# A change to a kernel

A Trainium2 kernel in raw Bass for eight cores. Each change is traced through the code before it is run; then its result is given, and at the end why.

## The reference

~~~python
import math
import jax, jax.numpy as jnp
from jax import lax
import numpy as np
D_MODEL = 1024
BATCH = 1
SEQ = 16384
DEPTH = 1
DEC_BATCH = 2
DEC_SEQ = 8192
PAST_LEN = 128
N_GROUPS = 3
WINDOWS = (128, 512, 2048)
DILATIONS = (1, 4, 16)
HEADS_PER_GROUP = 8
HEAD_DIM = 64
ATTN_WIDTH = HEADS_PER_GROUP * HEAD_DIM
QKV_WIDTH = N_GROUPS * ATTN_WIDTH
CONV_WIDTH = 512
CONV_K = 3
N_BRANCH = 2
IN_WIDTH = 3 * QKV_WIDTH + ATTN_WIDTH + 4 * CONV_WIDTH + N_BRANCH * D_MODEL
RMS_EPS = 1e-6
NEG_BIG = -1e30
kernel_name = "hybrid_dilated_attn_shortconv_encoder"
def _alibi_slopes():
    n = N_GROUPS * HEADS_PER_GROUP
    s = 2.0 ** (-8.0 * np.arange(1, n + 1) / n)
    return jnp.asarray(s.astype(np.float32).reshape(N_GROUPS, HEADS_PER_GROUP))
def _split_points():
    sizes = [QKV_WIDTH, QKV_WIDTH, QKV_WIDTH, ATTN_WIDTH,
             CONV_WIDTH, CONV_WIDTH, CONV_WIDTH, CONV_WIDTH, N_BRANCH * D_MODEL]
    return [int(v) for v in np.cumsum(sizes)[:-1]]
def _rmsnorm(x, g):
    xf = x.astype(jnp.float32)
    y = xf * lax.rsqrt(jnp.mean(xf * xf, axis=-1, keepdims=True) + RMS_EPS) * g.astype(jnp.float32)
    return y.astype(x.dtype)
def _dilated_band_attention(q, k, v, dil, radius, slopes):
    B, S, H, Dh = q.shape
    L = S // dil
    blk = radius
    nb = -(-L // blk)
    Lp = nb * blk
    def to_res(t):
        return t.reshape(B, L, dil, H, Dh).transpose(0, 2, 1, 3, 4)
    qr, kr, vr = to_res(q), to_res(k), to_res(v)
    qb = jnp.pad(qr, ((0, 0), (0, 0), (0, Lp - L), (0, 0), (0, 0))).reshape(B, dil, nb, blk, H, Dh)
    def key_windows(t):
        tp = jnp.pad(t, ((0, 0), (0, 0), (blk, blk + Lp - L), (0, 0), (0, 0)))
        tb = tp.reshape(B, dil, nb + 2, blk, H, Dh)
        return jnp.concatenate([tb[:, :, :-2], tb[:, :, 1:-1], tb[:, :, 2:]], axis=3)
    kw, vw = key_windows(kr), key_windows(vr)
    s = jnp.einsum('brnqhd,brnkhd->brhnqk', qb, kw,
                   preferred_element_type=jnp.float32) * (1.0 / math.sqrt(Dh))
    n_idx = jnp.arange(nb)[:, None, None]
    qpos = n_idx * blk + jnp.arange(blk)[None, :, None]
    kpos = (n_idx - 1) * blk + jnp.arange(3 * blk)[None, None, :]
    rel = jnp.abs(kpos - qpos)
    valid = (rel <= radius) & (kpos >= 0) & (kpos < L)
    dist = (rel * dil).astype(jnp.float32)
    bias = -slopes[:, None, None, None] * dist[None]
    s = jnp.where(valid, s + bias, NEG_BIG)
    m = jnp.max(s, axis=-1, keepdims=True)
    p = jnp.exp(s - m)
    den = jnp.sum(p, axis=-1)
    o = jnp.einsum('brhnqk,brnkhd->brnqhd', p, vw.astype(jnp.float32))
    o = o / jnp.transpose(den, (0, 1, 3, 4, 2))[..., None]
    lse = (m[..., 0] + jnp.log(den)).transpose(0, 1, 3, 4, 2)
    o = o.reshape(B, dil, Lp, H, Dh)[:, :, :L].transpose(0, 2, 1, 3, 4).reshape(B, S, H, Dh)
    lse = lse.reshape(B, dil, Lp, H)[:, :, :L].transpose(0, 2, 1, 3).reshape(B, S, H)
    return o, lse
def _layer(x, norm_g, w_in, b_gate, conv_w, w_attn_out, w_conv_out, w_o):
    B, S, _ = x.shape
    hn = _rmsnorm(x, norm_g)
    proj = jnp.einsum('bsd,de->bse', hn, w_in)
    q, k, v, z_a, hc, gb, gc, z_b, g = jnp.split(proj, _split_points(), axis=-1)
    shp = (B, S, N_GROUPS, HEADS_PER_GROUP, HEAD_DIM)
    q, k, v = q.reshape(shp), k.reshape(shp), v.reshape(shp)
    slopes = _alibi_slopes()
    outs, lses = [], []
    for gi in range(N_GROUPS):
        dil = DILATIONS[gi]
        radius = WINDOWS[gi] // (2 * dil)
        o, l = _dilated_band_attention(q[:, :, gi], k[:, :, gi], v[:, :, gi], dil, radius, slopes[gi])
        outs.append(o)
        lses.append(l)
    wts = jax.nn.softmax(jnp.stack(lses), axis=0)
    attn = jnp.einsum('gbsh,gbshd->bshd', wts, jnp.stack(outs))
    attn = attn.reshape(B, S, ATTN_WIDTH).astype(x.dtype)
    a = jnp.einsum('bsc,cd->bsd', jax.nn.silu(z_a) * attn, w_attn_out)
    u = gc * hc
    up = jnp.pad(u, ((0, 0), (1, 1), (0, 0)))
    conv = conv_w[0] * up[:, :-2] + conv_w[1] * up[:, 1:-1] + conv_w[2] * up[:, 2:]
    c = jnp.einsum('bsc,cd->bsd', jax.nn.silu(z_b) * (gb * conv), w_conv_out)
    gates = jax.nn.sigmoid(g + b_gate)
    g_a, g_c = jnp.split(gates, N_BRANCH, axis=-1)
    merged = g_a * a + g_c * c
    return x + jnp.einsum('bsd,de->bse', merged, w_o)
def setup_inputs(seed: int = 0) -> dict:
    key = jax.random.key(seed)
    ks = jax.random.split(key, 10)
    f32 = jnp.float32
    x_prompt = jax.random.normal(ks[0], (BATCH, SEQ, D_MODEL), f32)
    x_sample = jax.random.normal(ks[1], (DEC_BATCH, DEC_SEQ, D_MODEL), f32)
    norm_g = 1.0 + 0.02 * jax.random.normal(ks[2], (DEPTH, D_MODEL), f32)
    w_in = jax.random.normal(ks[3], (DEPTH, D_MODEL, IN_WIDTH), f32) * D_MODEL ** -0.5
    b_gate = 0.01 * jax.random.normal(ks[4], (DEPTH, N_BRANCH * D_MODEL), f32)
    conv_w = jax.random.normal(ks[5], (DEPTH, CONV_K, CONV_WIDTH), f32) * CONV_K ** -0.5
    w_attn_out = jax.random.normal(ks[6], (DEPTH, ATTN_WIDTH, D_MODEL), f32) * ATTN_WIDTH ** -0.5
    w_conv_out = jax.random.normal(ks[7], (DEPTH, CONV_WIDTH, D_MODEL), f32) * CONV_WIDTH ** -0.5
    w_o = jax.random.normal(ks[8], (DEPTH, D_MODEL, D_MODEL), f32) * D_MODEL ** -0.5
    final_g = 1.0 + 0.02 * jax.random.normal(ks[9], (D_MODEL,), f32)
    return {"x_prompt": x_prompt, "x_sample": x_sample, "norm_g": norm_g, "w_in": w_in,
            "b_gate": b_gate, "conv_w": conv_w, "w_attn_out": w_attn_out,
            "w_conv_out": w_conv_out, "w_o": w_o, "final_g": final_g}
def reference(x_prompt, x_sample, norm_g, w_in, b_gate, conv_w, w_attn_out, w_conv_out, w_o, final_g):
    hp, hs = x_prompt, x_sample
    for l in range(DEPTH):
        hp = _layer(hp, norm_g[l], w_in[l], b_gate[l], conv_w[l], w_attn_out[l], w_conv_out[l], w_o[l])
        hs = _layer(hs, norm_g[l], w_in[l], b_gate[l], conv_w[l], w_attn_out[l], w_conv_out[l], w_o[l])
    y_prompt = _rmsnorm(hp, final_g)
    y_sample = _rmsnorm(hs, final_g)
    return (y_prompt, y_sample)
~~~

## The kernel

This version passes the check below. Parts that the changes do not touch are left out, as marked.

~~~python
import contextlib
import numpy as np
import ml_dtypes
import concourse.bass as bass
import concourse.mybir as mybir
from concourse.bass_utils import run_bass_kernel_spmd
F32 = mybir.dt.float32
BF16 = mybir.dt.bfloat16
AF = mybir.ActivationFunctionType
ALU = mybir.AluOpType
NCORES = 8
D = 1024
INW = 9216
TOK_CORE = 4096
NOWN = 2048
XROWS = 6144
OWN0 = 1024
EPS = 1e-6
DIL = (1, 4, 16)
KTN = (17, 20, 32)
KOV = (1, 4, 16)
VB_T = 192
NT = XROWS // 128
WT = XROWS
X_BYTES = 84224
C_Q, C_K, C_V, C_ZA, C_HC, C_GB, C_GC, C_ZB, C_G = 0, 1536, 3072, 4608, 5120, 5632, 6144, 6656, 7168
CF_HB, CF_CW, CF_FL, CF_BG, CF_MH = 0, 16, 28, 32, 48
def _slopes():
    n = 24
    s = 2.0 ** (-8.0 * np.arange(1, n + 1) / n)
    return s.astype(np.float32).reshape(3, 8)
def _etab():
    sl = _slopes()
    out = np.zeros((24, 128, 256), np.float32)
    off = np.arange(128).astype(np.int64)
    for t, base in enumerate((-64, 64)):
        ad = np.abs((off[:, None] + base) - off[None, :])
        valid = ad <= 64
        for g in range(3):
            for h in range(8):
                e = np.exp((-sl[g, h] * DIL[g]) * ad.astype(np.float32)).astype(np.float32)
                out[g * 8 + h, :, t * 128:(t + 1) * 128] = np.where(valid, e, 0.0)
    return out.astype(ml_dtypes.bfloat16)
def _patterns():
    idx = np.arange(128)
    p = np.zeros((128, 2, 64), np.float32)
    p[:, 0, :] = (idx < 64)[:, None]
    p[:, 1, :] = (idx >= 64)[:, None]
    return p.astype(ml_dtypes.bfloat16).reshape(128, 128)
class View:
    def __init__(self, ap2d):
        self.t = ap2d.tensor
        self.off = ap2d.offset
        self.ps = ap2d.ap[0][0]
        self.base = ap2d
    def ap(self, col, dims, p0=0, npart=128):
        return bass.AP(self.t, self.off + p0 * self.ps + col, [[self.ps, npart]] + [list(d) for d in dims])
    def cols(self, c0, n, p0=0, npart=128):
        return self.ap(c0, [[1, n]], p0, npart)
class Signal:
    def __init__(self, name, step=1):
        self.name, self.step = name, step
        self.total, self.sent, self.at = 0, 0, {}
        self.h = None
    def plan(self, key):
        self.total += self.step
        self.at[key] = self.total
    def done(self, ins, key):
        self.sent += self.step
        assert self.at[key] == self.sent, (self.name, key)
        ins.then_inc(self.h, self.step)
class Lane:
    def __init__(self, eng, own=None):
        self.e, self.own = eng, own
        self.met, self.held, self.n = {}, None, 0
    def wait_ge(self, sig, value):
        if value <= self.met.get(sig.name, 0):
            return
        self.met[sig.name] = value
        if self.held is not None:
            self.e.wait_ge(*self.held)
        self.held = (sig.h, value)
    def do(self, ins):
        if self.held is not None:
            ins._wait_ge(*self.held)
            self.held = None
        return ins
    def start(self):
        if self.held is not None:
            self.e.wait_ge(*self.held)
            self.held = None
        return self.e
    def keep(self, ins):
        self.do(ins).then_inc(self.own.h, 1)
        self.n += 1
    def wait_kept(self):
        self.wait_ge(self.own, self.n)
TILES = [8, 9, 10, 11, 7] + list(range(12, 41)) + list(range(0, 7)) + list(range(41, 48))
UNITS = [(hp, h, g) for hp in range(4) for h in range(2) for g in (2, 1, 0)]
CONV = [(0, 0), (1, 0), (0, 1), (1, 1), (2, 0), (3, 0), (2, 1), (3, 1)]
CONV += [(ct, c) for c in range(2, 8) for ct in range(4)]
ROLES = ("hc", "gc", "zb", "gb")
WBLOCKS = []
# ... lines 104 to 112 left out
def block_of(u, what):
    hp, h, g = UNITS[u]
    return (hp * 2 + h) * 10 + (9 if what == "za" else 3 * (2 - g) + "qkv".index(what))
def stage_a():
    part = lambda k, whats, ts: [("part", k, what, t) for t in ts for what in whats]
    out = [("load", 0), ("gain",)] + [("load", i) for i in range(1, 9)] + [("consts",)]
    out += [("cw", 0, 0), ("stat", 0), ("cw", 0, 1), ("stat", 1), ("cw", 0, 2), ("norm", 0), ("tr", 0), ("ht", 0)]
    out += part(0, ["hc"], [0])
    out += [("stat", 2), ("cw", 0, 3), ("norm", 1), ("tr", 1), ("ht", 1)]
    out += part(0, ["gc"], [0]) + part(0, ["hc", "gc"], [1])
    out += [("stat", 3), ("cw", 1, 0), ("norm", 2), ("tr", 2), ("ht", 2)]
    out += part(0, ["zb"], [0, 1]) + part(0, ROLES[:3], [2])
# ... lines 125 to 142 left out
    stat, norm, moved = 9, 9, []
# ... lines 144 to 162 left out
def pieces(u):
    hp, h, g = UNITS[u]
    nload = KOV[g] if h else 0
    out = [("q", u, c) for c in range(4)]
    if g == 0:
        out += [("k", u, 128 * h + 512 * c, 512) for c in range(4)]
        if not h:
            out.append(("k", u, 2048, 128))
    else:
        out += [("k", u, 512 * c, 512) for c in range(nload // 4, KTN[g] // 4)]
    return out + [("v", u, t0, min(4, KTN[g] - t0)) for t0 in range(nload, KTN[g], 4)]
def start_unit(u):
    return [("ustart", u)], [] if UNITS[u][1] else [("save", u)]
LEAD = 4
def shares(u, n):
    first = 6 if u > 0 and UNITS[u - 1][2] == 0 else (n + 3) // 4
    rest = n - first
    return [first] + [rest * (b + 1) // 3 - rest * b // 3 for b in range(3)]
def stage_b():
    out = []
    taken, issued = [0], [4]
    def ahead(n):
        while issued[0] < min(taken[0] + n, len(WBLOCKS)):
            out.append(("w", issued[0]))
            issued[0] += 1
    def take(u):
        taken[0] += 4 if UNITS[u][2] == 0 else 3
# ... lines 190 to 194 left out
    for u, (hp, h, g) in enumerate(UNITS):
# ... lines 196 to 204 left out
        else:
# ... lines 206 to 208 left out
            work = pieces(u + 1)
        n = shares(u, len(work))
        for b in range(4):
            mine, work = work[:n[b]], work[n[b]:]
            if g == 0:
                mine.append(("za", u, b))
            fin = (u, b - 1) if g == 0 and b else (u - 1, 3) if g == 2 and u and not b else None
            out.append(("s", u, 2 * b))
            if fin and not b:
                out += [("den",) + fin, ("rec",) + fin + (0,), ("rec",) + fin + (1,)]
            out.append(("s", u, 2 * b + 1))
# ... lines 220 to 223 left out
            out += mine[:-1] + [("av", u, 2 * b)]
            if fin and b:
                out.append(("rec",) + fin + (1,))
            out += mine[-1:] + [("av", u, 2 * b + 1)]
            if b == 3:
                out += end
            if g == 0:
                out.append(("thz", u, b))
            if fin and b:
                out.append(("muls",) + fin)
    ahead(8)
    return out
def stage_c():
    last = len(UNITS) - 1
    out = [("den", last, 3), ("rec", last, 3, 0)]
    mm = [0]
    def tick(b0):
        i = mm[0]
        out.append(("out", i, b0))
        mm[0] += 1
        if i:
            out.append(("fin", i - 1))
        if i + 2 < 28:
            out.append(("x3", i + 2))
    for n in range(64):
# ... lines 249 to 254 left out
        if n + LEAD < 64:
            out += [("gate",) + divmod(n + LEAD, 8) + (j,) for j in range(2)]
        if c > 0 and dt % 2 == 1:
            tick(6)
        if dt == 7 and c + 2 < 8:
            out.append(("chunk", c + 2))
        if n == 47:
# ... lines 262 to 266 left out
STAGE_A, STAGE_B, STAGE_C = stage_a(), stage_b(), stage_c()
def x_slot(i):
    return i if i < 8 else 8 + i % 6
def halves(i):
    return [(i, 0), (i, 1)] if i == 31 else [i]
def half_cols(key):
    return (512 * key[1], 512) if isinstance(key, tuple) else (0, 1024)
class Signals:
    def __init__(self):
        self.made = []
        def S(name, step=1):
            self.made.append(Signal(name, step))
            return self.made[-1]
        self.tr = S("s_tr")
        self.cp = S("s_convproj")
        self.pj = S("s_proj")
        self.sc = S("s_scores")
        self.ov = S("s_values")
        self.gt = S("s_gateproj")
        self.br = S("s_branch")
        self.wo = S("s_outproj")
        self.sq = S("s_square")
        self.hta = S("s_hT_act")
        self.hc = S("s_hc")
        self.sz = S("s_silu")
        self.ea = S("s_edge_act")
        self.qk = S("s_qk")
        self.ex = S("s_exp")
        self.va = S("s_v_act")
        self.dn = S("s_den")
        self.th = S("s_tanh_za")
        self.tg = S("s_tanh_gate")
        self.sq2 = S("s_square_out")
        self.cst = S("s_consts")
        self.nm = S("s_norm")
        self.htd = S("s_hT_dve")
        self.u = S("s_u")
        self.gz = S("s_gz")
        self.ed = S("s_edge_dve")
        self.gcs = S("s_gcs")
        self.one = S("s_ones")
        self.vb = S("s_v")
        self.rec = S("s_reciprocal")
        self.mk = S("s_masked")
        self.oacc = S("s_acc_dve")
        self.thz = S("s_silu_za")
        self.gst = S("s_ga")
        self.sg = S("s_gated")
        self.mg = S("s_merged")
        self.xs = S("s_resid")
        self.yn = S("s_y")
        self.rstd = S("s_rstd")
        self.rstd2 = S("s_rstd_out")
        self.act_own, self.dve_own, self.pool_own = S("s_act_own"), S("s_dve_own"), S("s_pool_own")
        many = lambda name, n: [S("%s%d" % (name, i), 16) for i in range(n)]
        self.d_xa, self.d_w, self.d_cw = many("d_xa", 14), many("d_w", 8), many("d_cw", 8)
        self.d_c, self.d_c2, self.d_gb, self.d_fg = S("d_c", 16), S("d_c2", 16), S("d_gb", 16), S("d_fg", 16)
        self.d_gcs, self.d_e = many("d_gcs", 2), many("d_e", 2)
        self.d_kl, self.d_vl, self.d_ks, self.d_vs = many("d_kl", 2), many("d_vl", 2), many("d_ks", 3), many("d_vs", 3)
        self.d_gst = many("d_gst", 2)
        self.d_la, self.d_lc = many("d_la", 2), many("d_lc", 2)
        self.d_wao, self.d_wco, self.d_gx, self.d_wo = S("d_wao", 16), S("d_wco", 16), many("d_gx", 8), many("d_wo", 8)
        self.d_x3, self.d_x3l, self.d_y = many("d_x3", 4), many("d_x3l", 4), many("d_y", 5)
        self.count()
    def count(self):
        self.hT = {}
        self.conv_use, self.piece_use, self.merge_use = [], [], []
        self.step_of = {}
        self.last_piece = {}
        early = [st for st in STAGE_B if st[0] == "gate"]
        for st in STAGE_A + STAGE_B + STAGE_C:
            kind, a = st[0], st[1:]
            if kind == "load":
                self.d_xa[x_slot(a[0])].plan(a[0])
            elif kind == "gain":
# ... lines 342 to 347 left out
            elif kind == "cw":
                n = 4 * a[0] + a[1]
                (self.d_w[n] if n < 8 else self.d_cw[n - 8]).plan(("cw", n))
            elif kind == "stat":
                self.sq.plan(a[0])
                self.rstd.plan(a[0])
# ... lines 354 to 357 left out
            elif kind == "ht":
                sig = self.htd if a[0] < 9 and a[0] % 2 else self.hta
                sig.plan(a[0])
                self.hT[TILES[a[0]]] = (sig, sig.at[a[0]])
            elif kind == "conv1":
                k = a[0]
# ... lines 364 to 424 left out
            elif kind == "muls":
                self.gst.plan(a)
                self.d_gst[(len(self.gst.at) - 1) % 2].plan(a)
            elif kind == "cw1":
                self.d_wao.plan(0)
# ... lines 430 to 437 left out
            elif kind == "chunk":
                self.d_la[a[0] % 2].plan(a[0])
                self.d_lc[a[0] % 2].plan(a[0])
            elif kind == "gate":
                self.gt.plan(a)
                self.tg.plan(a)
                (self.piece_use if st in early else self.merge_use).append(st)
            elif kind == "br":
                self.br.plan(a)
                self.sg.plan(a)
                self.merge_use.append(st)
            elif kind == "merge":
                self.mg.plan(a)
            elif kind == "x3":
                self.x3_signal(a[0]).plan(a[0])
            elif kind == "out":
                self.wo.plan((a[0], 0))
                self.wo.plan((a[0], 1))
                for key in halves(a[0]):
                    self.xs.plan(key)
                    self.sq2.plan(key)
                self.rstd2.plan(a[0])
            elif kind == "fin":
                for key in halves(a[0]):
                    self.yn.plan(key)
                    self.d_y[4 if key == (31, 1) else a[0] % 4].plan(key)
        self.fin_no = {key: n for n, key in enumerate(self.gst.at)}
        self.av_no = {key: n for n, key in enumerate(self.ov.at)}
        self.av_keys = list(self.ov.at)
        self.s_no = {key: n for n, key in enumerate(self.sc.at)}
        self.s_keys = list(self.sc.at)
        self.piece_no = {key: n for n, key in enumerate(self.piece_use)}
        self.conv_no = {key: n for n, key in enumerate(self.conv_use)}
        self.merge_no = {key: n for n, key in enumerate(self.merge_use)}
        self.fin_keys = list(self.gst.at)
    def x3_signal(self, i):
        return self.d_x3l[i - 28] if i >= 28 else self.d_x3[i % 4]
    def conv_read(self, use):
        k, what = use
        sig = {"hc": self.hc, "gc": self.u, "zb": self.sz, "gb": self.gz, "edge": self.ed}[what]
        return sig, sig.at[k]
    def piece_signal(self, use):
        if use[0] == "v":
            return self.va if UNITS[use[1]][2] == 2 else self.vb
        return self.qk
    def piece_read(self, use):
        if use[0] == "za":
            return self.thz, self.thz.at[use[1:]]
        if use[0] == "gate":
            return self.tg, self.tg.at[use[1:]]
        sig = self.piece_signal(use)
        return sig, sig.at[use]
    def merge_read(self, use):
        sig = self.tg if use[0] == "gate" else self.sg
        return sig, sig.at[use[1:]]
def build_program():
    nc = bass.Bass("TRN2", target_bir_lowering=False)
    xw = nc.dram_tensor("xw", [XROWS, D], F32, kind="ExternalInput")
    w_in = nc.dram_tensor("w_in", [INW, D], F32, kind="ExternalInput")
    w_ao = nc.dram_tensor("w_ao", [512, D], F32, kind="ExternalInput")
    w_co = nc.dram_tensor("w_co", [512, D], F32, kind="ExternalInput")
    w_o = nc.dram_tensor("w_o", [D, D], F32, kind="ExternalInput")
    gvec = nc.dram_tensor("gvec", [D], F32, kind="ExternalInput")
    fgvec = nc.dram_tensor("fgvec", [D], F32, kind="ExternalInput")
    cfp_d = nc.dram_tensor("cfp", [128, 32], F32, kind="ExternalInput")
    cbf_d = nc.dram_tensor("cbf", [128, 256], BF16, kind="ExternalInput")
    et_d = nc.dram_tensor("etab", [24 * 128, 256], BF16, kind="ExternalInput")
    y_d = nc.dram_tensor("y", [TOK_CORE, D], F32, kind="ExternalOutput")
    ga_d = nc.dram_tensor("ga_s", [4 * 128, TOK_CORE], BF16)
    gc_d = nc.dram_tensor("gc_s", [4 * 128, TOK_CORE], BF16)
    k_d = [nc.dram_tensor("k_s%d" % g, [128, KOV[g] * 128], BF16) for g in range(3)]
    v_d = [nc.dram_tensor("v_s%d" % g, [128, KOV[g] * VB_T], BF16) for g in range(3)]
    S = Signals()
    with contextlib.ExitStack() as es:
        def sb(name, shape, dt):
            return es.enter_context(nc.sbuf_tensor(name, shape, dt))
# ... lines 514 to 516 left out
        X_t = sb("X", [128, X_BYTES // 2], BF16)
        cf_t = sb("cf", [128, 64], F32)
        stat_t = sb("stat", [128, 32], F32)
        cbf_t = sb("cbfs", [128, 256], BF16)
        patt_t = sb("patt", [128, 128], BF16)
        ps_t = es.enter_context(nc.psum_tensor("ps", [128, 4096], F32))
        for s in S.made:
            s.h = es.enter_context(nc.semaphore(s.name))
        hnT, wbf, etv, cf, stat = View(hnT_t[:]), View(wbf_t[:]), View(et_t[:]), View(cf_t[:]), View(stat_t[:])
        patc, patt, ident = View(cbf_t[:, 0:128]), View(patt_t[:]), View(cbf_t[:, 128:256])
        def xb(boff, nbytes, dt):
            a = X_t[:, boff // 2:(boff + nbytes) // 2]
            return View(a.bitcast(F32) if dt == F32 else a)
        def bank(b, nb=1):
            return View(ps_t[:, 512 * b:512 * (b + nb)])
        def bank_bf(b):
            return View(ps_t[:, 512 * b:512 * (b + 1)].bitcast(BF16))
# ... lines 534 to 536 left out
        U_ = [xb(40960 + 2064 * i, 2064, F32) for i in range(4)]
        GZ_ = [xb(49216 + 2056 * i, 2056, F32) for i in range(4)]
# ... lines 539 to 555 left out
        GA_ = [xb(16384, 4096, BF16), xb(40960, 4096, BF16)]
        GC_ = [xb(20480, 4096, BF16), xb(45056, 4096, BF16)]
# ... lines 558 to 563 left out
        def mrg(m, dt):
            return xb(24576 + (8 * m + dt) * 1024, 1024, BF16).base
        def tg(c, dt, j):
            return tg_[(2 * (8 * c + dt) + j) % 8]
        def conv_cols(k):
            ct, c = CONV[k]
            a0 = 1 if c == 0 else 0
            return ct, c, a0, (513 - a0 if c == 7 else 512 - a0)
        def tiles_of(g, quad, bi):
            if g == 0:
                return 4 * quad + bi, 4 * quad + bi + 1
            if g == 1:
                return 4 * bi + quad, 4 * (bi + 1) + quad
            return 4 * quad + bi, 16 + 4 * quad + bi
        def k_start(g, h):
            return OWN0 + NOWN * h - 64 * DIL[g]
        def spread(g, dst, c, per):
            if g == 0:
                return dst.ap(512 * c, [[1, 512]]), [[1, 512]]
            if g == 1:
                return dst.ap(128 * c, [[512, 4], [1, 128]]) if per else dst.ap(512 * c, [[128, 4], [1, 128]]), [[1, 4], [4, 128]]
            return dst.ap(2048 * (c // 4) + 32 * (c % 4), [[128, 16], [1, 32]]), [[1, 16], [16, 32]]
        def unit_ready(u):
            p = pieces(u)
            return [x for x in p if x[0] != "v"][-1], [x for x in p if x[0] == "v"][-1]
        SA_LAST = {b: S.conv_read([u for n, u in enumerate(S.conv_use) if (n + 1) % 6 == b][-1]) for b in range(6)}
        SA_LAST[6], SA_LAST[7] = S.hT[TILES[46]], S.hT[TILES[47]]
        PB_RING = (0, 1, 7)
        PB_LAST = {b: S.piece_read([u for n, u in enumerate(S.piece_use) if PB_RING[n % 3] == b][-1]) for b in PB_RING}
        LAST_U = len(UNITS) - 1
        def sync_program(e):
            sp = Lane(e)
            for st in STAGE_A + STAGE_B + STAGE_C:
# ... lines 597 to 694 left out
                elif kind == "fin":
                    i = a[0]
                    if i == 30:
                        for s in S.made:
                            if s.step == 16 and s.total and s not in S.d_y:
                                sp.wait_ge(s, s.total)
                    for key in halves(i):
                        c0, n = half_cols(key)
                        sp.wait_ge(S.yn, S.yn.at[key])
                        S.d_y[4 if key == (31, 1) else i % 4].done(sp.start().dma_start(
                            out=bass.AP(y_d, 128 * i * D + c0, [[D, 128], [1, n]]), in_=x3_[i].cols(c0, n)), key)
            for s in S.made:
                if s.step == 16 and s.total:
                    sp.wait_ge(s, s.total)
            sp.start()
        def gpsimd_program(e):
            po = Lane(e, S.pool_own)
            nstat = [0]
            def weights(sig, key, dst, col):
                sig.done(po.start().dma_start(out=dst, in_=bass.AP(w_in, col * D, [[D, 128], [1, D]])), key)
            def inverse_rms(sum_sig, key, out_sig):
                c0 = 3 * (nstat[0] % 8)
                nstat[0] += 1
                po.wait_ge(sum_sig, sum_sig.at[key])
                po.keep(e.tensor_scalar(out=stat.cols(c0 + 1, 1), in0=stat.cols(c0, 1), scalar1=1.0 / D,
                                        scalar2=EPS, op0=ALU.mult, op1=ALU.add))
                po.wait_kept()
                out_sig.done(po.do(e.tensor_tensor(out=stat.cols(c0 + 2, 1), in0=stat.cols(c0 + 1, 1),
                                                   in1=cf.cols(CF_MH, 1), op=ALU.pow)), key)
            po.keep(e.memset(cf.cols(CF_MH, 1), -0.5))
            for st in STAGE_A + STAGE_B + STAGE_C:
                kind, a = st[0], st[1:]
                if kind == "cw":
                    ct, j = a
                    n = 4 * ct + j
                    weights(S.d_w[n] if n < 8 else S.d_cw[n - 8], ("cw", n), cw[n].base,
                            (C_HC, C_GC, C_ZB, C_GB)[j] + ct * 128)
                elif kind == "stat":
                    inverse_rms(S.sq, a[0], S.rstd)
                elif kind == "out" and a[0] < 31:
                    inverse_rms(S.sq2, a[0], S.rstd2)
                elif kind == "out":
                    c0 = 3 * (nstat[0] % 8)
                    po.wait_ge(S.sq2, S.sq2.at[31, 0])
                    po.keep(e.tensor_scalar(out=stat.cols(30, 1), in0=stat.cols(c0, 1), scalar1=1.0 / D,
                                            scalar2=EPS, op0=ALU.mult, op1=ALU.add))
                    po.wait_ge(S.sq2, S.sq2.at[31, 1])
                    po.wait_kept()
                    po.keep(e.tensor_scalar(out=stat.cols(c0 + 1, 1), in0=stat.cols(31, 1), scalar1=1.0 / D,
                                            scalar2=stat.cols(30, 1), op0=ALU.mult, op1=ALU.add))
                    po.wait_kept()
                    S.rstd2.done(po.do(e.tensor_tensor(out=stat.cols(c0 + 2, 1), in0=stat.cols(c0 + 1, 1),
                                                       in1=cf.cols(CF_MH, 1), op=ALU.pow)), 31)
                elif kind == "w":
                    b = a[0]
                    if b < 8:
                        po.wait_ge(S.cp, S.cp.at[S.step_of[b // 4, 7], "edge"])
                    else:
                        po.wait_ge(S.pj, S.pj.at[S.last_piece[b - 8]])
                    weights(S.d_w[b % 8], b, wbf.cols((b % 8) * 1024, 1024), WBLOCKS[b])
                elif kind == "cw1":
                    po.wait_ge(S.ov, S.ov.at[LAST_U - 1, 7])
                    S.d_wao.done(po.start().dma_start(out=wao.ap(0, [[D, 4], [1, D]]),
                                                      in_=bass.AP(w_ao, 0, [[D, 128], [128 * D, 4], [1, D]])), 0)
                    S.d_wco.done(po.start().dma_start(out=wco.ap(0, [[D, 4], [1, D]]),
                                                      in_=bass.AP(w_co, 0, [[D, 128], [128 * D, 4], [1, D]])), 0)
                elif kind == "cw3":
                    po.wait_ge(S.pj, S.pj.at[unit_ready(LAST_U - 3)[1]])
                    for i in range(8):
                        dt, j = 4 + i // 2, i % 2
                        weights(S.d_gx[i], 0, gx_[i].base, C_G + 1024 * j + dt * 128)
                elif kind == "cw2":
                    po.wait_ge(S.gst, S.gst.total)
                    for dt in range(8):
                        S.d_wo[dt].done(po.start().dma_start(out=wo_[dt].base,
                                                             in_=bass.AP(w_o, dt * 128 * D, [[D, 128], [1, D]])), 0)
        def tensor_program(e):
            pe = Lane(e)
            def wait_tokens(t0, n):
                for t in range(t0 // 128, (t0 + n - 1) // 128 + 1):
                    pe.wait_ge(*S.hT[t])
            def project(bk, w, t0, n, c0=0):
                for kt in range(8):
                    ins = pe.do(e.matmul(bank(bk).cols(c0, n), lhsT=w.cols(kt * 128, 128), rhs=hnT.cols(kt * WT + t0, n),
                                         start=(kt == 0), stop=(kt == 7)))
                return ins
            def conv_bank(use):
                n = S.conv_no[use]
                if n >= 6:
                    sig, v = S.conv_read(S.conv_use[n - 6])
                    pe.wait_ge(sig, v)
                return (n + 1) % 6
            def piece_bank(use):
                n = S.piece_no[use]
                b = PB_RING[n % 3]
                sig, v = S.piece_read(S.piece_use[n - 3]) if n >= 3 else SA_LAST[b]
                pe.wait_ge(sig, v)
                return b
            def merge_bank(use):
                n = S.merge_no[use]
                b = n % 6
                if n >= 6:
                    sig, v = S.merge_read(S.merge_use[n - 6])
                elif b in PB_LAST:
                    sig, v = PB_LAST[b]
                else:
                    sig, v = S.ex, S.ex.total
                pe.wait_ge(sig, v)
                return b
            def piece_weights(b):
                pe.wait_ge(S.d_w[b % 8], S.d_w[b % 8].at[b])
                return View(wbf_t[:, (b % 8) * 1024:(b % 8 + 1) * 1024])
            def conv_weights(ct, what):
                n = 4 * ct + ROLES.index(what)
                sig = S.d_w[n] if n < 8 else S.d_cw[n - 8]
                pe.wait_ge(sig, sig.at["cw", n])
                return cw[n]
            def convolution(k, whats):
                ct, c = CONV[k]
                for what in whats:
                    wait_tokens(OWN0 + 512 * c, 512)
                    w = conv_weights(ct, what)
                    S.cp.done(project(conv_bank((k, what)), w, OWN0 + 512 * c, 512), (k, what))
            def transposes(i):
                bk = 6 + i % 2
                if i == 0:
                    pe.wait_ge(S.d_c, 16)
                if i >= 2:
                    pe.wait_ge(*S.hT[TILES[i - 2]])
                pe.wait_ge(S.nm, S.nm.at[i])
                for kt in range(8):
                    ins = pe.do(e.transpose(out=bank_bf(bk).cols(kt * 128, 128), in_=xn_[i % 4].cols(kt * 128, 128),
                                            identity=ident.base))
                S.tr.done(ins, i)
            for st in STAGE_A:
                kind, a = st[0], st[1:]
                if kind == "tr":
                    transposes(a[0])
                elif kind == "part":
                    k, what, t = a
                    ct, c = CONV[k]
# ... lines 836 to 839 left out
                    if t is None or t == 3:
                        S.cp.done(ins, (k, what))
                elif kind == "edge" or kind == "conv2" and a[0] >= 3:
                    k = a[0]
                    ct, c = CONV[k]
# ... lines 845 to 980 left out
        def scalar_program(e):
            ac = Lane(e, S.act_own)
            nstat = [0]
            def square_sum(src, out, sig, key):
                c0 = 3 * (nstat[0] % 8)
                nstat[0] += 1
                sig.done(ac.do(e.activation(out=out, in_=src, func=AF.Square, accum_out=stat.cols(c0, 1))), key)
            def copy(out, in_):
                return ac.do(e.activation(out=out, in_=in_, func=AF.Copy))
# ... lines 990 to 1026 left out
            for st in STAGE_B + STAGE_C:
                kind, a = st[0], st[1:]
                if kind in ("q", "k"):
# ... lines 1030 to 1033 left out
                    if u >= 2:
                        ac.wait_ge(S.sc, S.sc.at[u - 2, 7])
                        hp2, h2, g2 = UNITS[u - 2]
                        if kind == "k" and not h2:
                            ac.wait_ge(S.d_ks[g2], S.d_ks[g2].at[u - 2])
                    elif u == 0:
# ... lines 1040 to 1049 left out
                    S.qk.done(copy(out, bank(b).ap(0, dims)), st)
                elif kind == "v" and UNITS[a[0]][2] == 2:
                    u, t0, n = a
                    b = PB_RING[S.piece_no[st] % 3]
# ... lines 1054 to 1063 left out
                elif kind == "s":
# ... lines 1065 to 1073 left out
                    for hh in range(2):
                        ac.wait_ge(S.sc, S.sc.at[a])
                        S.ex.done(ac.do(e.activation(out=prv.cols(hh * 512, 512), in_=bank(2 + 2 * (n % 2) + hh).cols(0, 512),
                                                     func=AF.Exp, scale=0.125)), a + (hh,))
                elif kind == "den":
                    u, cc = a
# ... lines 1080 to 1085 left out
                elif kind == "za":
# ... lines 1087 to 1090 left out
                    ac.wait_ge(S.pj, S.pj.at[st])
                    S.th.done(ac.do(e.activation(out=th_[k].base, in_=bank(b).cols(0, 512), func=AF.Tanh, scale=0.5)), a)
                elif kind == "gate":
                    c, dt, j = a
                    if 8 * c + dt >= 4:
                        ac.wait_ge(S.mg, S.mg.at[divmod(8 * c + dt - 4, 8)])
                    b = PB_RING[S.piece_no[st] % 3] if st in S.piece_no else S.merge_no[st] % 6
                    ac.wait_ge(S.gt, S.gt.at[a])
                    S.tg.done(ac.do(e.activation(out=tg(c, dt, j).base, in_=bank(b).cols(0, 512), func=AF.Tanh,
                                                 bias=cf.cols(CF_HB + 8 * j + dt, 1), scale=0.5)), a)
                elif kind == "out":
                    i = a[0]
                    if i >= 1:
                        ac.wait_ge(S.sq2, S.sq2.at[i - 1])
                    if i < 31:
                        ac.wait_ge(S.xs, S.xs.at[i])
                        square_sum(x3_[i].base, junk.base, S.sq2, i)
                    else:
                        for hf, col in ((0, 3 * (nstat[0] % 8)), (1, 31)):
                            ac.wait_ge(S.xs, S.xs.at[i, hf])
                            S.sq2.done(ac.do(e.activation(out=junk.cols(512 * hf, 512), in_=x3_[i].cols(512 * hf, 512),
                                                          func=AF.Square, accum_out=stat.cols(col, 1))), (i, hf))
        def vector_program(e):
            dv = Lane(e, S.dve_own)
            nstat = [0]
            nmasked = [0]
            def inverse_rms_col():
                c0 = 3 * (nstat[0] % 8)
                nstat[0] += 1
                return stat.cols(c0 + 2, 1)
            for st in STAGE_A:
                kind, a = st[0], st[1:]
                if kind == "consts2":
                    dv.wait_ge(S.d_c2, 16)
                    dv.keep(e.tensor_scalar(out=cf.cols(CF_HB, 16), in0=cf.cols(CF_BG, 16), scalar1=0.5,
                                            scalar2=None, op0=ALU.mult))
                    dv.wait_ge(S.d_c, 16)
                    for k in range(2):
                        ins = dv.do(e.tensor_scalar(out=patt.cols(64 * k, 64), in0=patc.cols(64 * k, 64),
                                                    scalar1=cf.cols(CF_FL + 3 * k, 1), scalar2=1.0,
                                                    op0=ALU.mult, op1=ALU.add))
                    S.cst.done(ins, "patt")
                elif kind == "norm":
                    i = a[0]
# ... lines 1135 to 1137 left out
                    S.nm.done(dv.do(e.scalar_tensor_tensor(out=xn_[i % 4].base, in0=xa[x_slot(i)].base, scalar=inverse_rms_col(),
                                                           in1=gb.base, op0=ALU.mult, op1=ALU.mult)), i)
                elif kind == "ht" and a[0] < 9 and a[0] % 2:
                    i = a[0]
                    dv.wait_ge(S.tr, S.tr.at[i])
                    S.htd.done(dv.do(e.tensor_copy(out=hnT.ap(TILES[i] * 128, [[WT, 8], [1, 128]]),
                                                   in_=bank_bf(6 + i % 2).ap(0, [[128, 8], [1, 128]]))), i)
                elif kind == "conv1":
# ... lines 1146 to 1151 left out
                    S.u.done(dv.do(e.tensor_tensor(out=U.cols(2, 512), in0=bank(bg).cols(0, 512), in1=hcs.base,
                                                   op=ALU.mult)), k)
                elif kind == "conv2":
                    k = a[0]
# ... lines 1156 to 1160 left out
                    S.gz.done(dv.do(e.tensor_tensor(out=GZ.cols(1, 512), in0=bank(bb).cols(0, 512), in1=sz.base,
                                                    op=ALU.mult)), k)
                    if c in (0, 7):
                        be = (S.conv_no[k, "edge"] + 1) % 6
                        dv.wait_ge(S.ea, S.ea.at[k])
                        S.ed.done(dv.do(e.tensor_tensor(out=U.cols(1 if c == 0 else 514, 1), in0=bank(be).cols(1, 1),
                                                        in1=hcs.cols(0, 1), op=ALU.mult)), k)
                        dv.wait_ge(S.ed, S.ed.at[k])
                    cw0, cw1, cw2 = (cf.cols(CF_CW + ct * 3 + j, 1) for j in range(3))
                    cav = ca.cols(0, n)
                    dv.wait_ge(S.u, S.u.at[k])
                    dv.keep(e.tensor_scalar(out=cav, in0=U.cols(a0 + 1, n), scalar1=cw1, scalar2=None, op0=ALU.mult))
                    dv.wait_kept()
                    dv.keep(e.scalar_tensor_tensor(out=cav, in0=U.cols(a0, n), scalar=cw0, in1=cav,
                                                   op0=ALU.mult, op1=ALU.add))
                    dv.wait_kept()
                    dv.keep(e.scalar_tensor_tensor(out=cav, in0=U.cols(a0 + 2, n), scalar=cw2, in1=cav,
                                                   op0=ALU.mult, op1=ALU.add))
                    if k >= 2:
                        dv.wait_ge(S.d_gcs[k % 2], S.d_gcs[k % 2].at[k - 2])
                    dv.wait_ge(S.gz, S.gz.at[k])
                    dv.wait_kept()
                    S.gcs.done(dv.do(e.tensor_tensor(out=gcs.cols(0, n), in0=cav, in1=GZ.cols(a0, n), op=ALU.mult)), k)
                    if c < 7:
                        dv.keep(e.tensor_copy(out=U.cols(0, 2), in_=U.cols(512, 2)))
                        dv.wait_ge(S.gcs, S.gcs.at[k])
                        dv.keep(e.tensor_copy(out=GZ.cols(0, 1), in_=GZ.cols(512, 1)))
            for st in STAGE_B + STAGE_C:
                kind, a = st[0], st[1:]
                if kind == "ustart":
# ... lines 1191 to 1199 left out
                    elif u == 0:
                        dv.wait_ge(S.nm, S.nm.total)
                    dv.keep(e.memset(vb32_[u % 2].ap(32 + nload * VB_T // 2, [[VB_T // 2, nt - nload], [1, 32]]),
                                     1.0019378662109375))
                    e0 = nt - nov if h else 0
                    dv.wait_ge(S.cst, S.cst.at["patt"])
                    dv.wait_kept()
                    S.one.done(dv.do(e.tensor_copy(out=vb_[u % 2].ap(64 + VB_T * e0, [[VB_T, nov], [1, 64]]),
                                                   in_=patt.ap(64 * h, [[0, nov], [1, 64]]))), u)
                elif kind == "v" and UNITS[a[0]][2] != 2:
                    u, t0, n = a
                    b = PB_RING[S.piece_no[st] % 3]
# ... lines 1212 to 1219 left out
                elif kind == "s":
# ... lines 1221 to 1224 left out
                    for hh in range(2):
                        p = prv.ap(hh * 512, [[256, 2], [1, 256]])
                        dv.wait_ge(S.ex, S.ex.at[a + (hh,)])
                        S.mk.done(dv.do(e.tensor_tensor(
                            out=p, in0=p, in1=etv.ap((hp % 2) * 1536 + (g * 2 + hh) * 256, [[0, 2], [1, 256]]),
                            op=ALU.mult)), a + (hh,))
                elif kind == "av":
                    u, i = a
                    g = UNITS[u][2]
                    quad, j = divmod(i, 2)
                    n = S.av_no[a]
                    if i == 0 and u:
                        dv.wait_ge(S.oacc, S.oacc.at[u - 1, 7])
                    dv.wait_ge(S.ov, S.ov.at[a])
# ... lines 1239 to 1241 left out
                    else:
# ... lines 1243 to 1246 left out
                        S.oacc.done(dv.do(e.tensor_tensor(out=out, in0=bank(6).ap(0, [[256, 2], [1, 256]]), in1=out,
                                                          op=ALU.add)), a)
                elif kind == "thz":
                    k = S.fin_no[a] % 2
                    b = PB_RING[S.piece_no[("za",) + a] % 3]
                    dv.wait_ge(S.th, S.th.at[a])
                    S.thz.done(dv.do(e.scalar_tensor_tensor(out=th_[k].base, in0=th_[k].base, scalar=1.0,
                                                            in1=bank(b).cols(0, 512), op0=ALU.add, op1=ALU.mult)), a)
                elif kind == "rec":
                    u, cc, hf = a
# ... lines 1257 to 1259 left out
                elif kind == "muls":
# ... lines 1261 to 1265 left out
                    dv.wait_ge(S.rec, S.rec.at[u, cc, 1])
                    dv.keep(e.tensor_tensor(out=rsc.cols(0, 512, 0, 64), in0=acc.cols(cc * 512, 512, 0, 64),
                                            in1=rsc.cols(0, 512, 0, 64), op=ALU.mult))
                    dv.keep(e.tensor_tensor(out=rsc.cols(0, 512, 64, 64), in0=acc.cols(NOWN + cc * 512, 512, 64, 64),
                                            in1=rsc.cols(0, 512, 64, 64), op=ALU.mult))
                    dv.wait_ge(S.thz, S.thz.at[a])
                    if n >= 2:
                        dv.wait_ge(S.d_gst[k], S.d_gst[k].at[S.fin_keys[n - 2]])
                    dv.wait_kept()
                    S.gst.done(dv.do(e.scalar_tensor_tensor(out=gst_[k].base, in0=rsc.base, scalar=0.5, in1=th.base,
                                                            op0=ALU.mult, op1=ALU.mult)), a)
                elif kind == "br":
                    c, dt, j = a
# ... lines 1279 to 1281 left out
                    dv.wait_ge(S.br, S.br.at[a])
                    S.sg.done(dv.do(e.scalar_tensor_tensor(out=t.base, in0=t.base, scalar=1.0, in1=bank(b).cols(0, 512),
                                                           op0=ALU.add, op1=ALU.mult)), a)
                elif kind == "merge":
                    c, dt = a
                    if c >= 2:
                        dv.wait_ge(S.wo, S.wo.at[4 * (c - 2) + 3, 1])
                    else:
                        dv.wait_ge(S.ov, S.ov.total)
                    dv.wait_ge(S.sg, S.sg.at[c, dt, 1])
                    S.mg.done(dv.do(e.tensor_tensor(out=mrg(c % 2, dt), in0=tg(c, dt, 0).base, in1=tg(c, dt, 1).base,
                                                    op=ALU.add)), a)
                elif kind == "out":
                    i, b0 = a
                    x3 = x3_[i]
                    dv.wait_ge(S.x3_signal(i), S.x3_signal(i).at[i])
                    for key in halves(i):
                        c0, n = half_cols(key)
                        dv.wait_ge(S.wo, S.wo.at[key if i == 31 else (i, 1)])
                        S.xs.done(dv.do(e.scalar_tensor_tensor(out=x3.cols(c0, n), in0=bank(b0, 2).cols(c0, n), scalar=0.5,
                                                               in1=x3.cols(c0, n), op0=ALU.mult, op1=ALU.add)), key)
                elif kind == "fin":
                    i = a[0]
                    x3 = x3_[i]
                    dv.wait_ge(S.d_fg, 16)
                    dv.wait_ge(S.rstd2, S.rstd2.at[i])
                    rms = inverse_rms_col()
                    for key in halves(i):
                        c0, n = half_cols(key)
                        S.yn.done(dv.do(e.scalar_tensor_tensor(out=x3.cols(c0, n), in0=x3.cols(c0, n), scalar=rms,
                                                               in1=fgV.cols(c0, n), op0=ALU.mult, op1=ALU.mult)), key)
        with nc.Block() as block:
            block.sync(sync_program)
            block.scalar(scalar_program)
            block.vector(vector_program)
            block.tensor(tensor_program)
            block.gpsimd(gpsimd_program)
        for s in S.made:
            assert s.name.endswith("_own") or s.sent == s.total, s.name
    return nc
_CACHE = {}
def _core_layout():
    lay = []
    for c in range(4):
        lay.append((0, 4096 * c, 16384))
    for b in range(2):
        for c in range(2):
            lay.append((1 + b, 4096 * c, 8192))
    return lay
# ... lines 1331 to 1352 left out
    for (sid, t0, S) in lay:
# ... lines 1354 to 1372 left out
~~~

## The check

Each version is built for the chip and then run in the instruction-level simulator with its race detector on. The run must end, and the outputs must be finite and agree with the reference within bounds. A version can fail by a data race, a semaphore race, a deadlock, NaN or inf, wrong values, a read of memory that it has not written, or a refusal by the build. The simulator fills memory that was never written with NaN and refuses most reads of bytes that still belong to an earlier tile. The race detector takes semaphore waits and drains, with what follows from them, as order. Queue order serves between TensorE's matmuls and transposes, except in the row-tile case below; on another engine it does not order a compute instruction's write after an earlier compute instruction's read, whatever the distance. It also counts as data races, when nothing orders them, two engines on one PSUM bank and 32-partition quadrant, reads included; two matmuls from different row tiles of one tiling mode into one bank and quadrant; and two Pool instructions in which different Q7 cores both read or both write the same 16 partitions, the cores being counted from each operand's start partition. A wait on an engine's compute instruction covers its earlier compute instructions. Most reads of SBUF or PSUM bytes last written under another tensor's name are refused, padding included.

## Change 1, to the kernel above

~~~diff
--- before.py
+++ after.py
@@ -24,7 +24,7 @@
 WT = XROWS
 X_BYTES = 84224
 C_Q, C_K, C_V, C_ZA, C_HC, C_GB, C_GC, C_ZB, C_G = 0, 1536, 3072, 4608, 5120, 5632, 6144, 6656, 7168
-CF_HB, CF_CW, CF_FL, CF_BG, CF_MH = 0, 16, 28, 32, 48
+CF_HB, CF_CW, CF_FL, CF_BG, CF_MH, CF_EPS = 0, 16, 28, 32, 48, 49
 def _slopes():
     n = 24
     s = 2.0 ** (-8.0 * np.arange(1, n + 1) / n)
@@ -297,6 +297,7 @@
         self.th = S("s_tanh_za")
         self.tg = S("s_tanh_gate")
         self.sq2 = S("s_square_out")
+        self.rms = S("s_rms_out")
         self.cst = S("s_consts")
         self.nm = S("s_norm")
         self.htd = S("s_hT_dve")
@@ -315,8 +316,11 @@
         self.mg = S("s_merged")
         self.xs = S("s_resid")
         self.yn = S("s_y")
+        self.part = S("s_first_half_out")
         self.rstd = S("s_rstd")
         self.rstd2 = S("s_rstd_out")
+        self.eps = S("s_eps")
+        self.eps.plan(0)
         self.act_own, self.dve_own, self.pool_own = S("s_act_own"), S("s_dve_own"), S("s_pool_own")
         many = lambda name, n: [S("%s%d" % (name, i), 16) for i in range(n)]
         self.d_xa, self.d_w, self.d_cw = many("d_xa", 14), many("d_w", 8), many("d_cw", 8)
@@ -456,7 +460,12 @@
                 for key in halves(a[0]):
                     self.xs.plan(key)
                     self.sq2.plan(key)
-                self.rstd2.plan(a[0])
+                if a[0] < 28:
+                    self.rstd2.plan(a[0])
+                else:
+                    self.rms.plan(a[0])
+                if a[0] == 31:
+                    self.part.plan(a[0])
             elif kind == "fin":
                 for key in halves(a[0]):
                     self.yn.plan(key)
@@ -722,6 +731,7 @@
                 out_sig.done(po.do(e.tensor_tensor(out=stat.cols(c0 + 2, 1), in0=stat.cols(c0 + 1, 1),
                                                    in1=cf.cols(CF_MH, 1), op=ALU.pow)), key)
             po.keep(e.memset(cf.cols(CF_MH, 1), -0.5))
+            S.eps.done(po.do(e.memset(cf.cols(CF_EPS, 1), EPS)), 0)
             for st in STAGE_A + STAGE_B + STAGE_C:
                 kind, a = st[0], st[1:]
                 if kind == "cw":
@@ -731,20 +741,8 @@
                             (C_HC, C_GC, C_ZB, C_GB)[j] + ct * 128)
                 elif kind == "stat":
                     inverse_rms(S.sq, a[0], S.rstd)
-                elif kind == "out" and a[0] < 31:
+                elif kind == "out" and a[0] < 28:
                     inverse_rms(S.sq2, a[0], S.rstd2)
-                elif kind == "out":
-                    c0 = 3 * (nstat[0] % 8)
-                    po.wait_ge(S.sq2, S.sq2.at[31, 0])
-                    po.keep(e.tensor_scalar(out=stat.cols(30, 1), in0=stat.cols(c0, 1), scalar1=1.0 / D,
-                                            scalar2=EPS, op0=ALU.mult, op1=ALU.add))
-                    po.wait_ge(S.sq2, S.sq2.at[31, 1])
-                    po.wait_kept()
-                    po.keep(e.tensor_scalar(out=stat.cols(c0 + 1, 1), in0=stat.cols(31, 1), scalar1=1.0 / D,
-                                            scalar2=stat.cols(30, 1), op0=ALU.mult, op1=ALU.add))
-                    po.wait_kept()
-                    S.rstd2.done(po.do(e.tensor_tensor(out=stat.cols(c0 + 2, 1), in0=stat.cols(c0 + 1, 1),
-                                                       in1=cf.cols(CF_MH, 1), op=ALU.pow)), 31)
                 elif kind == "w":
                     b = a[0]
                     if b < 8:
@@ -1110,6 +1108,15 @@
                             ac.wait_ge(S.xs, S.xs.at[i, hf])
                             S.sq2.done(ac.do(e.activation(out=junk.cols(512 * hf, 512), in_=x3_[i].cols(512 * hf, 512),
                                                           func=AF.Square, accum_out=stat.cols(col, 1))), (i, hf))
+                    if i >= 28:
+                        c0 = 3 * ((nstat[0] if i == 31 else nstat[0] - 1) % 8)
+                        part, bias = (stat.cols(c0, 1), cf.cols(CF_EPS, 1)) if i < 31 else (stat.cols(31, 1), stat.cols(30, 1))
+                        if i == 31:
+                            ac.wait_ge(S.part, S.part.at[i])
+                        ac.wait_ge(S.eps, 1)
+                        ac.wait_ge(S.sq2, S.sq2.at[halves(i)[-1]])
+                        S.rms.done(ac.do(e.activation(out=stat.cols(c0 + 1, 1), in_=part, func=AF.Sqrt, bias=bias,
+                                                      scale=1.0 / D)), i)
         def vector_program(e):
             dv = Lane(e, S.dve_own)
             nstat = [0]
@@ -1300,11 +1307,21 @@
                         dv.wait_ge(S.wo, S.wo.at[key if i == 31 else (i, 1)])
                         S.xs.done(dv.do(e.scalar_tensor_tensor(out=x3.cols(c0, n), in0=bank(b0, 2).cols(c0, n), scalar=0.5,
                                                                in1=x3.cols(c0, n), op0=ALU.mult, op1=ALU.add)), key)
+                    if i == 31:
+                        dv.wait_ge(S.sq2, S.sq2.at[i, 0])
+                        S.part.done(dv.do(e.tensor_scalar(out=stat.cols(30, 1), in0=stat.cols(3 * ((len(TILES) + i) % 8), 1),
+                                                          scalar1=1.0 / D, scalar2=EPS, op0=ALU.mult, op1=ALU.add)), i)
                 elif kind == "fin":
                     i = a[0]
                     x3 = x3_[i]
                     dv.wait_ge(S.d_fg, 16)
-                    dv.wait_ge(S.rstd2, S.rstd2.at[i])
+                    if i < 28:
+                        dv.wait_ge(S.rstd2, S.rstd2.at[i])
+                    else:
+                        c0 = 3 * (nstat[0] % 8)
+                        dv.wait_ge(S.rms, S.rms.at[i])
+                        dv.keep(e.reciprocal(out=stat.cols(c0 + 2, 1), in_=stat.cols(c0 + 1, 1)))
+                        dv.wait_kept()
                     rms = inverse_rms_col()
                     for key in halves(i):
                         c0, n = half_cols(key)
~~~

### Trace

1. The diff, hunk by hunk.
- `CF_EPS = 49` names a column of `cf_t` [128, 64].
- New signals `rms`, `part` and `eps` are made, and `eps` is planned once under key 0.
- `count`: `rstd2` is planned only for out 0..27, `rms` for 28..31, `part` for 31.
- Pool: a second memset writes EPS into cf column 49 and increments `eps`.
- Pool: the statistics for out 28..31 are removed, the special block for 31 included.
- ACT: for i >= 28 a Sqrt activation writes stat column c0+1 and increments `rms`.
- DVE: at out 31 a `tensor_scalar` writes stat column 30 and increments `part`.
- DVE: fin for i >= 28 waits on `rms` and writes a reciprocal into c0+2.

2. Do the three engines agree on columns? `TILES` has 5 + 29 + 7 + 7 = 48 entries, so each engine's `nstat` stands at 48 after the 48 stats and norms. ACT adds one in `square_sum` for each out below 31. At out 28 it is 77 afterwards, and `nstat[0] - 1` = 76, mod 8 = 4, so c0 = 12. Out 29 gives 15 and out 30 gives 18. At out 31 `square_sum` is not called, so `nstat[0]` = 79, mod 8 = 7, c0 = 21. DVE's fin 28 reads `nstat` before `inverse_rms_col()`: 76, c0 = 12; fin 31 has 79, c0 = 21. The `part` source is 3 * ((48 + 31) % 8) = 21. All agree, and 30 and 31 lie outside the ring's columns 0..23.

3. Is the arithmetic the same? For 28..30 the result is 1 / sqrt(sum/D + EPS), with `bias` = column 49 and `scale=1.0 / D`. For 31, column 30 = half0/D + EPS, and ACT takes sqrt(column31/D + column30). EPS enters once. The removed Pool `pow` with -0.5 gave the same quantity. The Trainium skill's ScalarE page gives out = func(scale * in + bias) and measures Sqrt at 58 ULP over [1,2), far below any plausible bound here. It warns only of `Rsqrt` and `Reciprocal` on this engine; the reciprocal here is on DVE.

4. Who writes column 49 before ACT reads it? Pool's memset does, with `S.eps.done(...)`; ACT calls `ac.wait_ge(S.eps, 1)`. The value is 1 after one increment, and planned and sent totals match. Visible uses put HB in 0..15, CW from 16, BG in 32..47 and MH at 48, so 49 is free of them. The lines that load `cfp` are left out; its width of 32 columns gives no printed sign of reaching 49. The two memsets write different columns and the same partitions per core.

5. Does each new read follow its write? On ACT the Sqrt of out 28 reads column 12, written by the preceding Square's accumulator on the same engine. Queue order is not enough, but `ac.wait_ge(S.sq2, S.sq2.at[halves(i)[-1]])` waits for that instruction's own increment. For 31 the key is (31, 1), so column 31 has landed too, and `S.part` orders column 30. `Lane.wait_ge` emits the older held wait before holding a new one, so both waits survive. On DVE the `part` instruction waits for `sq2` at (31, 0), which covers column 21. The reciprocal waits on `rms`, and the multiply reading c0+2 waits through `dv.keep` and `dv.wait_kept()`.

6. Does the write of column 13 by ACT at out 28 collide with Pool's use of it for out 20? Slot 68 mod 8 = 4 is the same slot. ACT's Square waited on `xs` 28. `tick` puts fin i-1 after out i, so DVE had passed fin 26 with its `rstd2` wait before out 28. That increment comes from Pool's last instruction for 26, later than Pool's work for 20. Ordered. For out 31, column 22 needs Pool's out 23; the same `rstd2` wait suffices, so the move away from `rstd2` in fins 28 and 29 takes no order away. The exact tail listing of outs 28..31 is left out.

7. Does DVE's reciprocal into column 14 race with fin 20's multiply reading column 14 as its scalar? A write after a read on DVE needs a wait. The reciprocal waits `rms` 28, and ACT produced that after `xs` 28, a DVE instruction later than fin 20. A wait on it covers DVE's earlier ones. Fin 31 into column 23 closes the same way through `xs` 31 over fin 23. Pool's earlier write of column 14 is ordered as in step 6.

8. Which waits left with the removed Pool blocks? Pool's wait on `sq2` protected the in-place write of `x3` in fin against ACT's read by Square. Now `rms` carries it: Sqrt waits `sq2` of the last half, then increments `rms`. For 31 both halves are covered. The sync engine's store still waits `yn`.

9. Can the tail deadlock? At out 31 DVE issues both `xs` halves before waiting `sq2` (31, 0). ACT needs only those for its two Squares, then waits `part`. DVE then issues `part` and proceeds. Sqrt 28..30 wait only on ACT's own increments and `eps`. Fin 30 waits `rms` 30, already issued by ACT. No cycle.

10. Do plan and done agree? `rms`: 28, 29, 30, 31 in order on ACT; `part`: once; `rstd2`: 0..27 on Pool, with fins below 28 the only printed waits. No printed line reads an `rstd2` key from 28 up. The printed list makes 128 signals, now 131, against 256 hardware semaphores; how many the builder keeps for itself is not shown.

11. Are the operands legal? Sqrt takes fp32 SBUF [128, 1] operands with a per-partition bias pointer, all at partition 0; the reciprocal is an SBUF operation on DVE, which does provide it. The skill says table loads for a changed set are placed by the back end. The gates with Tanh end by n = 59 in the loop, so the switch falls in the tail.

12. Forecast: no suspicion stayed open. The riskiest new access is DVE's write of c0+2, closed by `dv.wait_ge(S.rms, S.rms.at[i])` through ACT's wait on `xs`. What remains is the unprinted tail order and constant load. The version is expected to pass.

Verdict before the run: it passes the check (chance of passing: 89 in 100).

### Result

The version passed the check. It also gave the right result on a Trainium2 chip.

## Why change 1 passed

A near version gave wrong values:

~~~text
output 0 (1, 16384, 1024): relative error 3.264e-02 (under 2e-2 is asked for); farthest at (0, 3989, 793): 2.5992958545684814 for 3.600973129272461
output 1 (2, 8192, 1024): relative error 3.294e-02 (under 2e-2 is asked for); farthest at (0, 3975, 360): 1.9221352338790894 for 3.4986495971679688
~~~

From that version to this one:

~~~diff
--- before.py
+++ after.py
@@ -1310,5 +1310,5 @@
                     if i == 31:
                         dv.wait_ge(S.sq2, S.sq2.at[i, 0])
-                        S.part.done(dv.do(e.tensor_scalar(out=stat.cols(30, 1), in0=stat.cols(3 * (nstat[0] % 8), 1),
+                        S.part.done(dv.do(e.tensor_scalar(out=stat.cols(30, 1), in0=stat.cols(3 * ((len(TILES) + i) % 8), 1),
                                                           scalar1=1.0 / D, scalar2=EPS, op0=ALU.mult, op1=ALU.add)), i)
                 elif kind == "fin":
~~~

The easiest place to break was the sum that DVE reads at out 31. The rule is in the code: ACT and DVE must name the same column, and each engine counts for itself. ACT writes the first half's sum at `3 * (nstat[0] % 8)` with its count at 48 + 31 = 79, column 21. DVE advances its count in `norm` and `fin`, and `tick` issues out i before fin i - 1. If the unprinted tail keeps that order, only fins 0 to 29 have run: 78, column 18, the full-row sum of out 30. `3 * ((len(TILES) + i) % 8)` gives 21 whatever the fins have done.

The near version used `nstat[0]`. Its message fits: local rows 3989 and 3975 lie in tile 31 (3968 to 4095), and the values are too small. A full row in place of a half makes the mean square about 1.5 times too big, so y shrinks to about 0.816. An 18.4 % error on 1/32 of the rows is about 3.2e-2; the message gives 3.264e-02 and 3.294e-02. It does not name the column; 18 is likely.

The Sqrt operands are held by `S.sq2`, `S.part` and `S.eps`, the reciprocal by `S.rms`.

The trace in hindsight. The forecast was right. Step 2 decided it: the `part` source is "3 * ((48 + 31) % 8) = 21", ACT's own column. It did not note that DVE's count would likely be 78 there, which is the near version's fault.

Step 3 is false in "It warns only of `Rsqrt` and `Reciprocal`": the same page also tells the reader to verify high-precision sqrt, calling its 65536 ULP budget loose. The pass on the simulator and the right result on the chip settle that accuracy for these inputs.

Steps 6, 9 and 11 rest partly on the left-out tail of `stage_c`, and step 4 on left-out constant loads; the pass supports them in the simulator.

To carry over. When work on a rotating statistics column moves to another engine, compute that engine's own slot counter at that point in its program, since a counter that advances in a later step lags the writer's.
